# A change to a kernel

A Trainium2 kernel in Tile. Each change is traced through the code before it is run; then its result is given, and at the end why.

## The inputs

From the reference program:

~~~python
D_MODEL = 1024
BATCH = 1
SEQ = 512
DEPTH = 2
HEAD_DIM = 64
ROPE_DIMS = HEAD_DIM // 4
ROPE_THETA = 500000.0
Q_BLOCK = 128
CONV_W = 3
CONV_WIDTH = 512
DIFF_HEADS = 4
DIFF_V_DIM = 2 * HEAD_DIM
NSA_HEADS = 8
NSA_GROUPS = 2
NSA_HPG = NSA_HEADS // NSA_GROUPS
CMP_BLOCK = 32
CMP_STRIDE = 16
SEL_BLOCK = 64
SEL_TOPK = 16
N_LOCAL_SEL = 2
WINDOW = 512
PHI_HIDDEN = 128
BRANCH_WIDTH = 512
N_BRANCHES = 3
D_FF = 2816
ALPHA = (2 * DEPTH) ** 0.25
BETA = (8 * DEPTH) ** -0.25
LN_EPS = 1e-5
NEG = -1e30
BIG = 1e30
COL_SIZES = (CONV_WIDTH, CONV_WIDTH, CONV_WIDTH,
             DIFF_HEADS * 2 * HEAD_DIM, DIFF_HEADS * 2 * HEAD_DIM, DIFF_HEADS * DIFF_V_DIM,
             NSA_HEADS * HEAD_DIM, 6 * NSA_GROUPS * HEAD_DIM, N_BRANCHES * NSA_HEADS,
             N_BRANCHES * D_MODEL)
D_IN = sum(COL_SIZES)
SPLIT_POINTS = tuple(int(c) for c in np.cumsum(COL_SIZES)[:-1])
GRID_W = 64
CTX_LEN = 256
EPS = 1e-6
NEG_2 = -1e30
FOURIER_WIDTH = D_MODEL // 2
NA_KH = 8
def setup_inputs(seed=0):
    out = dict(first_inputs(seed))
    for name, value in second_inputs(seed + 1).items():
        if name != "x":
            out[name + "_2"] = value
    return out
def setup_inputs(seed=0):
    import zlib
    import numpy as np
    out = dict(_drawn_inputs(seed))
    spreads = {}
    factors = {'diff_lambda': 6.265,
     'diff_subln': 8.0,
     'nsa_cmp_pos': 7.435,
     'ffn_conv_b': 5.475,
     'ada_b_2': 2.976,
     'norm1_g_2': 8.0,
     'norm2_g_2': 6.324,
     'ev_q_norm_2': 8.0,
     'ev_k_norm_2': 8.0,
     'ev_sink_2': 8.0,
     'od_q_norm_2': 8.0,
     'od_k_norm_2': 8.0,
     'od_rel_bias_2': 25.041}
    for name, (base, spread) in spreads.items():
        noise = np.random.default_rng([zlib.crc32(name.encode()), seed]).standard_normal(out[name].shape)
        drawn = base * np.exp(spread * noise) if base else spread * noise
        out[name] = __import__('jax').numpy.asarray(drawn.astype(out[name].dtype))
    for name, factor in factors.items():
        out[name] = (out[name] * factor).astype(out[name].dtype)
    return out
~~~

## The kernel

This version passes the check below. Parts that the changes do not touch are left out, as marked.

~~~python
import math
from contextlib import ExitStack
import numpy as np
import concourse.bass as bass
import concourse.tile as tile
from concourse import mybir
F32 = mybir.dt.float32
F32R = mybir.dt.float32r
BF = mybir.dt.bfloat16
AF = mybir.ActivationFunctionType
OP = mybir.AluOpType
AX = mybir.AxisListType
D = 1024
SEQ = 512
NT = SEQ // 128
KT = D // 128
DEPTH = 2
# ... lines 18 to 21 left out
BIG = 3e38
FF = 2816
FFT = FF // 128
PARTS = ((0, 10), (10, 22))
PARTSX = ((0, 8), (8, 16), (16, 22))
PARTSC = ((0, 6), (6, 12), (12, 18), (18, 22))
WRAW = 4
# ... lines 29 to 43 stand in the diff
def raw(ap):
    return ap.bitcast(F32)
class Gen:
    def __init__(self, ctx, tc, t):
        self.nc, self.tc, self.t = tc.nc, tc, t
        p = lambda n, b, **k: ctx.enter_context(tc.tile_pool(name=n, bufs=b, **k))
        self.cp = p("consts", 1)
        self.wp = p("wraw", WRAW)
        self.hp = p("wsplit", WSPLIT)
        self.pp = p("psum", 4, space=bass.MemoryType.PSUM)
        self.dp = p("scratch", 1, space=bass.MemoryType.DRAM)
        self.fq, self.budget, self.todo = [], 0.0, None
        self.bg, self.credit, self.rate = None, 0.0, 0.0
        nc = self.nc
        self.ident = self.const("ident")
        self.mhalf = self.cp.tile([128, 1], F32, name="mhalf", tag="mhalf")
# ... lines 60 to 71 stand in the diff
        return self.tile("R", name, [128, 512], F32R)[:, :n]
    def half(self, new, name, n):
        if name in self.pending:
            return self.pending.pop(name)[:, 256:256 + n]
        self.pending[name] = s = new(name)
        return s[:, :n]
    def FH(self, name, n=256):
        return self.half(self.F, name, n)
    def RH(self, name, n=256):
        return self.half(self.R, name, n)
    def small(self, name, shape, dt=F32, bufs=3):
        return self.ph.tile(list(shape), dt, name=name, tag=name, bufs=bufs)
    def P(self, tag="A", name="ps"):
        return self.pp.tile([128, 512], F32, name=name, tag=tag)
    def const(self, name, dt=F32, pool=None):
        src = self.t["c_" + name]
        pool = pool or self.cp
        if dt is F32:
            b = pool.tile(list(src.shape), F32, name=name, tag=name)
            self.load(b, src)
            return b
        if name not in ("ident",):
            b = pool.tile(list(src.shape), F32, name=name, tag=name)
            self.load(b, src)
        else:
            b = self.ident
        o = pool.tile(list(src.shape), dt, name=name + "n", tag=name + "n")
        self.nc.vector.tensor_copy(o, b)
        return o
    def load(self, dst, src):
        return self.nc.sync.dma_start(dst, src)
    def later(self, gen):
        self.fq.append(gen)
    def fill(self, us):
        self.budget = min(self.budget + us, us)
        while self.budget > 0 and self.fq:
            try:
                self.budget -= next(self.fq[0])
            except StopIteration:
                self.fq.pop(0)
    def drain(self, gen=None):
        if gen is not None:
            for _ in gen:
                pass
# ... lines 116 to 121 stand in the diff
        r = self.wp.tile([128, 1024], F32, name="wr", tag="wr")[:, :n]
        self.load(r, src)
        if held:
            c = shape[2]
            h, l = ([self.R("w" + a, c) for _ in range(shape[1])] for a in "hl")
            for k in range(shape[1]):
# ... lines 128 to 130 left out
        h = self.hp.tile([128, 1024], F32R, name="wh", tag="wh")[:, :n]
        l = self.hp.tile([128, 1024], F32R, name="wl", tag="wl")[:, :n]
        nc.scalar.copy(h, r)
        nc.vector.tensor_sub(l, r, raw(h))
        if self.bg is not None:
            self.credit += self.rate
            while self.credit >= 1.0:
                self.credit -= 1.0
                next(self.bg, None)
        return tuple(a.rearrange("p (a b) -> p a b", b=shape[2]) for a in (h, l))
    def split(self, src, hi, lo, scale=None):
# ... lines 142 to 148 left out
    def split_r(self, src, name, scale=None):
        n = src.shape[-1]
        if n == 512:
            a, b = self.R(name + "h"), self.R(name + "l")
        else:
            t = self.R(name)
            a, b = t[:, :n], t[:, 256:256 + n]
        self.split(src, a, b, scale=scale)
        return a, b
    def mm3(self, out, lh, ll, rh, rl, start, stop):
        mm = self.nc.tensor.matmul
        mm(out, lh, rh, start=start, stop=False)
        mm(out, lh, rl, start=False, stop=False)
        mm(out, ll, rh, start=False, stop=stop)
    def gemm_a(self, src, op, kt, n=SEQ, tag="G"):
        h, l = self.weight(src, (128, kt, 128))
        ps = self.P(tag)[:, :n]
# ... lines 166 to 170 left out
    def gemms_a(self, srcs, op, n=SEQ, tag="G"):
        kt, hd = KT, HEAD
        ws = [self.weight(src, (128, kt, 128)) for src in srcs[:hd]]
        ps = [self.P(tag)[:, :n] for _ in range(hd)]
        for a in range(2):
            ts = slice(a * n // 2, (a + 1) * n // 2)
# ... lines 177 to 181 left out
        for src in srcs[hd:]:
            yield self.get(self.gemm_a(src, op, kt, n))
    def gemm_b(self, srcs, cols, op, nt, done, outer=1, tag="G", head=0, there=None):
        kt = sum(n for _, n in srcs)
        ps = [self.P(tag)[:, :cols] for _ in range(nt)]
        k0, held = 0, []
        def step(i, k, h, l):
            xh, xl = op(k)
            ts = slice(i * 128, i * 128 + 128)
# ... lines 191 to 201 left out
        for c, (src, n) in enumerate(srcs):
# ... lines 203 to 220 left out
    def pairs(self, w, toks, done, whole=False, tag="G"):
        nb = len(toks) // 2
        ps = [self.P(tag) for _ in range(nb)]
        ws = []
        for c in range(2):
# ... lines 226 to 230 left out
            for j, k in ([(j, k) for j in js for k in ks] if whole else [(j, k) for k in ks for j in js]):
                (s, i), (h, l) = toks[j], ws[k // 4]
                ts = slice(i * 128, i * 128 + 128)
# ... lines 234 to 244 left out
    def transposed(self, xn, st, i, perm=False, ab=None):
        nc = self.nc
        for hf in range(2):
# ... lines 248 to 267 left out
            else:
                ts = slice(i * 128, i * 128 + 128)
# ... lines 270 to 272 left out
        for hf in range(2):
# ... lines 274 to 277 left out
        e.tensor_scalar(out, src, scale, eps, op0=OP.mult, op1=OP.add)
        e.tensor_tensor(out, out, self.mhalf.to_broadcast(list(out.shape)), op=OP.pow)
# ... lines 280 to 296 left out
        for hf in range(2):
# ... lines 298 to 318 left out
    def heads_t(self, z, c, ident=None):
        ps = self.P()
        for i in range(len(z)):
            self.nc.tensor.transpose(ps[:, i * 128:i * 128 + 128], z[i][:, c:c + 128], ident or self.ident)
        return ps[:, :len(z) * 128]
    def stack(self, ps, e, key, scale=None):
# ... lines 325 to 328 left out
        new = self.R if n > 256 else self.RH
        def hi(dst):
            if scale is None:
                nc.scalar.copy(dst, ps[own])
            else:
                nc.scalar.activation(dst, ps[own], AF.Copy, scale=scale[own])
        def lo(dst, h):
            if scale is None:
                nc.vector.tensor_sub(dst, ps[own], raw(h))
            else:
                nc.vector.scalar_tensor_tensor(dst, ps[own], scale[own], raw(h), op0=OP.mult, op1=OP.subtract)
        a = new("stk", n)
        hi(a[lower])
        if not key:
            lo(a[upper], a[lower])
            return a
        hi(a[upper])
        b = self.low(n)
        lo(b[lower], a[lower])
# ... lines 348 to 354 stand in the diff
        self.turn[n] += 1
        return self.lows[n][(self.turn[n] - 1) % self.bufs["L"]]
    def scores(self, out, q, k, ks, stop=True):
        mm = self.nc.tensor.matmul
        mm(out, q, k[0][:, ks], start=True, stop=False)
        mm(out, q, k[1][:, ks], start=False, stop=stop)
    def new_e(self):
        a, b, c = self.F("ea"), self.F("eb"), self.FH("ec")
        return [a[:, 0:128], c, a[:, 128:512], b]
    def causal_exp(self, qa, k, sums, fill):
        nc = self.nc
        es = self.new_e()
        for i in (3, 2, 1, 0):
            n = 128 * (i + 1)
            ps = self.P()
            self.scores(ps[:, :n], qa[:, i * 128:i * 128 + 128], k, slice(0, n), False)
            nc.tensor.matmul(ps[:, n - 128:n], self.identb, self.cmask, start=False, stop=True)
            nm = self.small("nmax", [128, 1], bufs=6)
# ... lines 373 to 377 left out
    def causal_pt(self, es, fill):
        nc = self.nc
        hl, where = [], {}
        for b, blocks in enumerate(self.PB):
# ... lines 382 to 393 left out
    def fold(self, y, po, odd, view=None):
        nc = self.nc
        own, oth = (slice(0, 64), slice(64, 128))[::-1 if odd else 1]
        v = view or (lambda a: a)
        nc.scalar.copy(y[own], v(po[oth]))
        nc.vector.tensor_add(y[own], y[own], v(po[own]))
    def over_sums(self, y, rc, ident, view=None):
        n = rc.shape[1]
        rb = self.F("rb") if n == NT else self.FH("rb")
        self.nc.gpsimd.tensor_copy(rb.rearrange("p (a d) -> p a d", d=64),
                                   rc.rearrange("p i e -> p (i e)")[:, :, None].to_broadcast([128, 2 * n, 64]))
        ps = self.P()[:, :n * 128]
        for i in range(n):
            self.nc.tensor.transpose(ps[:, i * 128:i * 128 + 128], rb[:, i * 128:i * 128 + 128], ident)
        v = view or (lambda a: a)
        self.nc.vector.tensor_mul(y, y, v(ps))
    def scale_rows(self, e, f):
        self.nc.vector.tensor_scalar(e, e, f, None, op0=OP.mult)
    def mixer1(self, l, xs, xin, xout, first):
# ... lines 413 to 425 left out
        zc, vst = [None] * NT, [None] * NT
        zq = [None] * NT
# ... lines 428 to 448 left out
        ya, yb, yc = [], [], []
# ... lines 450 to 467 left out
        def branch(b, ys, first=False, last=False):
            if b == 0:
                ys = [self.split_r(y, "ya") for y in ys]
            for j in range(KT):
                if j % 2 == 0:
                    wh, wl = self.weight(t["w_branch"][l, b, j // 2], (128, 4, 256))
# ... lines 474 to 490 left out
        self.drain(diff_proj(0, zd, vd))
# ... lines 492 to 505 left out
        for h in range(4):
# ... lines 507 to 555 left out
            self.drain()
# ... lines 557 to 572 left out
                w = self.wp.tile([128, 1024], F32, name="wr", tag="wr")
# ... lines 574 to 586 left out
        ps = self.P()
        nc.tensor.matmul(ps[:, 0:64], w2[:, 0].rearrange("p a d -> p (a d)"), hid[0], start=True, stop=True)
        kc = self.small("kc", [128, 2, 2, 32], F32R, bufs=1)
# ... lines 590 to 647 left out
            def s1(h, m):
                kk = (ks, kw)[m]
                sums = self.small("nsum", [128, NT])
                es = self.causal_exp(qs[h], kk, sums, NF[0])
                nc.vector.reciprocal(sums, sums)
                nc.vector.tensor_mul(sums, sums, ga[:, :, g * 4 + h, 1 + m])
                return es, sums
            def s2(es, rc):
                for i in range(NT):
                    self.scale_rows(es[i], rc[:, i:i + 1])
                return self.causal_pt(es, NF[1])
# ... lines 659 to 684 left out
        self.drain()
        self.drain(branch(2, yc, last=True))
# ... lines 687 to 695 left out
        for hf in range(2):
# ... lines 697 to 704 left out
            self.drain(self.gemm_b([(t["w_o"][l, hf, c], 2) for c in range(4)], 512, lambda k: mg[k], NT, dn,
                                   outer=OUTER if hf else 1, tag="G" if hf else "A"))
        self.after_all()
    def ffn1(self, l, xin, parts, whole, mid=None):
# ... lines 709 to 720 left out
        for p, (f0, f1) in enumerate(parts):
# ... lines 722 to 725 left out
            for f in range(f0, f1):
                c2 = []
# ... lines 728 to 746 left out
            for hf in range(2):
# ... lines 748 to 758 left out
                if end and hf:
                    self.drain(self.bg)
                    self.bg = None
                self.drain(self.gemm_b([(t["ffn_w_down"][l, hf, f0 // 2 + c], 2) for c in range(nk // 2)], 512,
# ... lines 763 to 765 left out
    def ada(self, l):
        nc, t = self.nc, self.t
        cb = []
# ... lines 769 to 777 left out
        for m in range(48):
            w = self.small("adaw", [128, D], bufs=2)
            self.load(w, t["ada_w_2"][l, m])
            for s in range(2):
# ... lines 782 to 784 left out
                nc.vector.scalar_tensor_tensor(j, w, 1.0, cb[s], op0=OP.mult, op1=OP.mult,
                                               accum_out=acc[s][:, m:m + 1])
# ... lines 787 to 811 left out
        for hf in range(2):
# ... lines 813 to 819 left out
        self.nc.scalar.activation(j, x, AF.Square, scale=1 / 32, accum_out=ss[:, hf:hf + 1])
# ... lines 821 to 838 left out
    def normed(self, z, ps, n, scale=1.0, then=None, pool=False):
# ... lines 840 to 856 left out
    def after_all(self, then=None):
        f, self.todo = self.todo, then
        if f is not None:
            f()
    def rope2(self, z, i, nh, tab):
# ... lines 862 to 866 left out
        for b in range(2):
            for a in range(2):
                e.tensor_mul(t5[:, :, a, b], z5[:, :, a, 1 - b], s5[:, None, a, b].to_broadcast([128, nh, 16]))
        z3 = z.rearrange("p (h d) -> p h d", d=64)
        e.tensor_mul(z3, z3, tab[:, i, 0:1, :].to_broadcast([128, nh, 64]))
# ... lines 872 to 890 stand in the diff
                nc.tensor.transpose(ps[:, o * 128:o * 128 + 128], es[i][0][:, a * 128:a * 128 + 128], ident)
# ... lines 892 to 905 stand in the diff
        u = [[None] * nt for _ in range(2)]
        ux = [[self.xp.tile([128, nt, 512], F32R, name="xu", tag="X", bufs=4) for _ in range(2)]
              for _ in range(2)] if nt == NT else None
        for i in range(nt):
            for gp in range(2):
                ps = self.P("G")
                ts = slice(i * 128, i * 128 + 128)
                for g in range(2):
                    h, l = ff[gp * 2 + g]
                    self.mm3(ps[:, g * 256:g * 256 + 256], h[:, ts], l[:, ts], self.dftc[0], self.dftc[1], True, True)
# ... lines 916 to 918 left out
                else:
                    u[gp][i] = self.split_r(ps, "u")
                yield 2.0
        if not ux:
            ps = [self.P("G")[:, :n] for _ in range(4)]
            for cs in range(2):
                wh, wl = self.weight(dft[cs], (128, nt, n))
# ... lines 926 to 933 left out
        ps = [self.P("G") for _ in range(4)]
        hn, hk = n // 2, nt // 2
        for par in range(2):
            wh, wl = self.weight(dft[par], (128, 2 * hk, hn))
# ... lines 938 to 955 left out
    def gated(self, srcs, op, nt, x, hf, g, tag, outer, after):
        nc = self.nc
        def dn(i, ps):
            if x[i][hf] is None:
                x[i][hf] = self.F("x")
                self.load(x[i][hf], self.xd[i, :, hf])
            self.gate_add(x[i][hf], ps, g[hf])
            if after is not None:
                after(i, hf)
        yield from self.gemm_b(srcs, 512, op, nt, dn, outer=outer, tag=tag)
        if after is not None:
            self.after_all()
# ... lines 968 to 978 left out
    def swiglu(self, l, st, x, g, after, parts):
        nc, t = self.nc, self.t
        op = lambda k: (st.op(0, k), st.op(1, k))
        ctx = st.nt < NT
        for p, (f0, f1) in enumerate(parts):
# ... lines 984 to 996 left out
            last = p == len(parts) - 1
# ... lines 998 to 1022 left out
    def sinks(self):
        sink = self.small("sink", [128, 2, 8], bufs=1)
# ... lines 1025 to 1027 left out
    def even_q(self, st, tabs, zq):
        def done(i, ps):
            zq[i] = self.F("zq")
            self.normed(zq[i], ps, 8, 0.125, tabs and (lambda: self.rope2(zq[i], i, 8, tabs[0])))
# ... lines 1032 to 1035 left out
    def even_kv(self, sc, sx, tab):
        zk, vst = [], []
        def done(b, ps):
            z = self.FH("zk")
            p3 = ps.rearrange("p (a c) -> p a c", a=2)
            def then():
                for a in range(2):
                    self.rope2(z[:, a * 128:a * 128 + 128], b * 2 - 2 + a, 2, tab)
            self.normed(z, p3[:, :, 0:128], 4, 1.0, then if b else None)
            zk.extend((z[:, :128], z[:, 128:]))
            for a in range(2):
                v = self.RH("vst").rearrange("p (g a) -> p g a", g=2)
                self.split(p3[:, a, 128:256].rearrange("p (g d) -> p g d", g=2), v[:, :, 0:64], v[:, :, 64:128])
                vst.append(v)
        self.drain(self.pairs(self.t["ev_w_in_kv_2"], [(sc, i) for i in range(2)] + [(sx, i) for i in range(NT)],
# ... lines 1051 to 1068 left out
    def sink_sum(self, out, nm, sums, sink, h, n):
        nc = self.nc
        sk = self.small("wsk", [128, NT])[:, :n]
        nc.scalar.activation(sk, nm, AF.Exp, bias=sink[:, 0, h:h + 1])
        for s in sums:
            nc.vector.tensor_add(sk, sk, s)
        nc.vector.reciprocal(out, sk)
    def even(self, sc, sx, y):
        nc, t = self.nc, self.t
        gcol = self.small("gcol", [128, 2], bufs=1)
        self.load(gcol, t["ev_qkcol_2"])
        sink = self.sinks()
        tabs = self.gain_tabs()
        zqc, zq, catc, ff, fo = [], [], [None] * KT, ([], []), ([], [])
        self.drain(self.even_q(sc, None, zqc))
        zkc, zk, vc, vst = self.even_kv(sc, sx, tabs[1])
        fill = [self.even_q(sx, tabs, zq), self.even_f((sc, sx), ff), self.fourier(ff[0], 2, t["c_dft256"], fo[0]),
                self.fourier(ff[1], NT, t["c_dft512"], fo[1])]
        for g in fill:
# ... lines 1088 to 1094 stand in the diff
            nm = self.small("cxnm", [128, 2])
            nc.vector.tensor_reduce(nm, ps.rearrange("p (i k) -> p i k", i=2), axis=AX.X, op=OP.max, negate=True)
            nc.vector.tensor_tensor(nm, nm, sink[:, 1, h:h + 1].to_broadcast([128, 2]), op=OP.min)
            e = self.F("e")
            sm = self.small("cxsm", [128, 2])
# ... lines 1100 to 1142 stand in the diff
        self.drain(self.mix_out(0, 1, sc, y, catc, t["ev_w_out_2"]))
        self.drain()
        def rest():
            s2 = Stream(self, sc.pool, 2)
            yield from self.swiglu(0, sc, y, lambda: self.mod(0, 1, 5),
                                   lambda: self.normed_after(y, s2, (1, 1, 0)), PARTSC)
            out.append(s2)
        out = []
# ... lines 1151 to 1188 stand in the diff
            cat[k] = self.split_r(yx[:, k - 4] if k > 3 else fo[1][k], "cat")
        self.drain(self.mix_out(0, 0, sx, None, cat, t["ev_w_out_2"]))
        return out[0]
    def mix_out(self, l, s, st, x, cat, w):
        g = self.mod(l, s, 2)
        ss = [None] * st.nt
        st.new()
        order = (2, 3, 0, 1) if l == 0 else (0, 1, 2, 3)
        keep = x is not None
        x = x or [[self.F("x") for _ in range(2)] for _ in range(NT)]
        if not keep:
            for hf in range(2):
                for i in range(NT):
                    self.load(x[i][hf], self.xd[i, :, hf])
# ... lines 1203 to 1211 left out
        for hf in range(2):
# ... lines 1213 to 1215 left out
    def odd(self, sc, st):
        nc, t = self.nc, self.t
        gcol = self.small("gcol", [128, 2], bufs=1)
        self.load(gcol, t["od_qkcol_2"])
        nc.vector.tensor_scalar(gcol[:, 0:1], gcol[:, 0:1], -0.125, None, op0=OP.mult)
        cat = [None] * KT
        mbs = [self.small(f"nam{i}", [128, 3, 64, 8], bufs=1) for i in range(2)]
        for mb in mbs:
            nc.gpsimd.memset(mb[:, :, 32:], 0.0)
        def proj(gr, zq, zk, vx):
            toks = [(sc, i) for i in range(2)] + [(st, i) for i in range(NT)]
            def zdone(zs):
                def dn(b, ps):
                    z = self.F("z")
                    self.normed(z, ps, 8, pool=True)
                    zs.extend((z[:, :256], z[:, 256:]))
                return dn
            def vdone(b, ps):
                for a in range(2):
                    v = self.R("vs").rearrange("p (h a) -> p h a", h=4)
                    self.split(ps[:, a * 256:a * 256 + 256].rearrange("p (h d) -> p h d", h=4),
                               v[:, :, 0:64], v[:, :, 64:128])
                    vx.append(v)
            yield from self.pairs(t["od_w_in_k_2"][gr], toks, zdone(zk), gr == 0)
            yield from self.pairs(t["od_w_in_q_2"][gr], toks[2:], zdone(zq), gr == 0)
            yield from self.pairs(t["od_w_in_v_2"][gr], toks, vdone, gr == 0)
        w = t["od_w_out_2"]
        x = [[None] * 2 for _ in range(NT)]
# ... lines 1244 to 1261 stand in the diff
            self.after_all()
        def keep(i):
# ... lines 1264 to 1349 stand in the diff
        self.g, self.pool, self.nt, self.n = g, pool, nt, nt * 128
        self.new()
    def new(self):
        if self.nt == NT:
            self.xt = [[self.pool.tile([128, 4, SEQ], F32R, name="xq", tag="X", bufs=4) for _ in range(2)]
                       for _ in range(2)]
        else:
            self.xt = [self.pool.tile([128, KT, self.n], F32R, name="xq", tag="X", bufs=2) for _ in range(2)]
# ... lines 1358 to 1361 left out
def emit(ctx, tc, t):
    g = Gen(ctx, tc, t)
# ... lines 1364 to 1366 left out
    xp = g.xp = ctx.enter_context(tc.tile_pool(name="xt", bufs=4))
    sx = Stream(g, xp, NT)
    for l in range(DEPTH):
        with ExitStack() as c:
# ... lines 1371 to 1385 left out
            s2 = Stream(g, xp, NT)
# ... lines 1387 to 1396 left out
    def rows(n, nt, src):
        y = [[g.small(f"{n}{i}{h}", [128, 512], bufs=1) for h in range(2)] for i in range(nt)]
        for i in range(nt):
            for h in range(2):
                g.load(y[i][h], src[i, :, h])
        return y
    with ExitStack() as cc:
        x2 = cc.enter_context(tc.tile_pool(name="xc", bufs=2))
        with ExitStack() as c:
            g.phase(c, "ffn1", **FFN1B)
            sx, sc = Stream(g, xp, NT), Stream(g, x2, 2)
            def ctx_norm():
                for i in range(2):
                    y = [g.F("y") for _ in range(2)]
                    for h in range(2):
                        g.load(y[h], t["ctx_2"][i, :, h])
                    g.rms_mod(y, sc, i, (0, 1, 0))
            def after():
                return g.ln_rows("ln2", DEPTH - 1), lambda i, x: g.rms_mod(x, sx, i, (0, 0, 0))
            g.ffn1(DEPTH - 1, s2, PARTSX, after, ctx_norm)
        with ExitStack() as c:
            g.phase(c, "even", **EVEN)
# ... lines 1419 to 1425 stand in the diff
        with ExitStack() as c:
            g.phase(c, "effn", **FFN2)
            x = rows("x", NT, g.xd)
            s2 = Stream(g, xp, NT)
            def last():
                def keep(i):
                    for h in range(2):
                        g.load(g.xd[i, :, h], x[i][h])
                return g.normed_after(x, s2, (1, 0, 0), True, keep)
            g.drain(g.swiglu(0, sx, x, lambda: g.mod(0, 0, 5), last, PARTSX))
        with ExitStack() as c:
            g.phase(c, "odd", **ODD)
            g.rident = g.const("rident", pool=g.ph)
            g.namask = g.const("namask", pool=g.ph)
            g.odd(sc, s2)
    with ExitStack() as c:
        g.phase(c, "offn", **FFN2)
        x = rows("x", NT, g.xd)
        def last():
            def dn(i, hf):
                g.load(t["out"][i, :, hf], x[i][hf])
            return dn
        g.drain(g.swiglu(1, s2, x, lambda: g.mod(1, 0, 5), last, PARTSX))
# ... lines 1449 to 1455 left out
def const_arrays2():
# ... lines 1457 to 1466 left out
    for v, (q0, k0) in enumerate(((0, 0), (16, 8), (48, 32))):
        qc = q0 + 15 - q // 8
        c0 = np.clip(qc - 8, 0, 48)[:, None]
        kc = k0 + np.arange(32)[None]
# ... lines 1471 to 1504 left out
def form_a(w):
    L, K, M = w.shape
    return w.reshape(L, K // 128, 128, M // 128, 128).transpose(0, 3, 2, 1, 4).reshape(L, M // 128, 128, K)
def form_b(w, cols=512):
    L, K, N = w.shape
    return (w.reshape(L, K // 256, 2, 128, N // cols, cols).transpose(0, 4, 1, 3, 2, 5)
            .reshape(L, N // cols, K // 256, 128, 2 * cols))
def layout(inp):
    a = {k: np.asarray(v) for k, v in inp.items()}
    L = DEPTH
# ... lines 1515 to 1534 left out
    cb = a["ffn_conv_b"].reshape(L, 1, 2, FFT, 128)
# ... lines 1536 to 1586 left out
~~~

## The check

Each version is built for the chip and then run in the instruction-level simulator with its race detector on. The run must end, and the outputs must be finite and agree with the reference within bounds. A version can fail by a data race, a semaphore race, a deadlock, NaN or inf, wrong values, a read of memory that it has not written, or a refusal by the build. The simulator fills memory that was never written with NaN and refuses most reads of bytes that still belong to an earlier tile. Tile gives a tile its slot at its first write; tiles of one tag take their slots in the order in which the code first writes them, while other ready work may be reordered; a deadlock over slots is found when the kernel is built.

## Change 1, to the kernel above

~~~diff
--- before.py
+++ after.py
@@ -29,15 +29,16 @@
 WSPLIT = 3
 OUTER = 4
 HEAD = 3
+PAD = 16
 BG = (0.85, -6.0)
 DF = (1.3, 4.0, 1.3, 1.0)
 NF = (1.6, 1.2, 1.2)
-EF = (1.3, 1.3, 1.3)
-OF = (0.85, 0.85, 0.85)
+EF = 1.3
+OF = (1.05, 0.55)
 MIX1 = dict(F=26, R=28, L=4)
 FFN1 = dict(F=18, R=34)
 FFN1B = dict(F=17, R=28)
-CF = (2.0, 3.0)
+CF = 2.5
 EVEN = dict(F=21, R=25, L=2)
 FFN2 = dict(F=18, R=30)
 ODD = dict(F=18, R=23, L=4)
@@ -60,12 +61,15 @@
         nc.vector.memset(self.mhalf, -0.5)
         self.ones = self.cp.tile([128, 1], F32, name="ones", tag="ones")
         nc.vector.memset(self.ones, 1.0)
+        self.pad = self.cp.tile([128, PAD], F32, name="pad", tag="pad")
+        nc.gpsimd.memset(self.pad, 0.0)
     def phase(self, ctx, name, **bufs):
         self.bufs, self.pending = bufs, {}
+        self.sp = ctx.enter_context(self.tc.tile_pool(name=name + "s", bufs=1))
         self.ph = ctx.enter_context(self.tc.tile_pool(name=name, bufs=1))
         self.lows, self.turn = {}, {}
     def tile(self, tag, name, shape, dt=F32):
-        return self.ph.tile(list(shape), dt, name=name, tag=tag, bufs=self.bufs[tag])
+        return self.sp.tile(list(shape), dt, name=name, tag=tag, bufs=self.bufs[tag])
     def F(self, name, n=512):
         return self.tile("F", name, [128, 512])[:, :n]
     def R(self, name, n=512):
@@ -116,6 +120,16 @@
             return
         while self.fq:
             self.drain(self.fq.pop(0))
+    def weave(self, gens, us):
+        gens = [g for g in gens if g is not None]
+        while gens:
+            for g in list(gens):
+                try:
+                    next(g)
+                except StopIteration:
+                    gens.remove(g)
+                else:
+                    self.fill(us)
     def weight(self, src, shape, held=False):
         nc = self.nc
         n = int(np.prod(shape[1:]))
@@ -348,7 +362,8 @@
         return a, b
     def low(self, n):
         if n not in self.lows:
-            self.lows[n] = [self.small(f"low{n}_{i}", [128, n], F32R, bufs=1) for i in range(self.bufs["L"])]
+            self.lows[n] = [self.sp.tile([128, n], F32R, name=f"low{n}_{i}", tag=f"low{n}_{i}", bufs=1)
+                            for i in range(self.bufs["L"])]
             self.turn[n] = 0
             for t in self.lows[n]:
                 self.nc.gpsimd.memset(raw(t[64:128]), 0.0)
@@ -872,19 +887,21 @@
         e.tensor_add(z, z, t)
     WB = tuple(tuple(range(max(0, i - 1), min(NT, i + 2))) for i in range(NT))
     WP = (((0, 0), (0, 1), (3, 2), (3, 3)), ((1, 0), (1, 1), (1, 2)), ((2, 1), (2, 2), (2, 3)))
-    def window_av(self, es, ident, fill, vst, vctx):
+    def window_av(self, es, ident, vst, vctx, done):
         nc = self.nc
         po = self.P()
-        hl, where = [], {}
-        for cb in range(2):
+        last = None
+        def ctx(cb):
             p = self.P()
             for i in range(NT):
                 nc.tensor.transpose(p[:, i * 128:i * 128 + 128], es[i][1][:, cb * 128:cb * 128 + 128], ident)
             ph = self.split_r(p, "pt")
-            self.fill(fill)
-            for a in range(2):
-                nc.tensor.matmul(po, vctx[cb], ph[a], start=(cb == 0 and a == 0), stop=False)
-        for b, blocks in enumerate(self.WP):
+            def av():
+                for a in range(2):
+                    nc.tensor.matmul(po, vctx[cb], ph[a], start=(cb == 0 and a == 0), stop=False)
+            return av
+        def window(b):
+            blocks = self.WP[b]
             ps = self.P()
             for o, (kb, i) in enumerate(blocks):
                 a = self.WB[i].index(kb)
@@ -892,14 +909,23 @@
             n = 128 * len(blocks)
             h, l = self.R("pth", n), self.R("ptl", n)
             self.split(ps[:, :n], h, l)
-            self.fill(fill)
-            for kb in sorted({k for k, _ in blocks}):
-                qs = [i for k, i in blocks if k == kb]
-                o = blocks.index((kb, qs[0])) * 128
-                for a, p in enumerate((h, l)):
-                    nc.tensor.matmul(po[:, qs[0] * 128:qs[-1] * 128 + 128], vst[kb], p[:, o:o + len(qs) * 128],
-                                     start=False, stop=(b == 2 and a == 1))
-        return po
+            def av():
+                for kb in sorted({k for k, _ in blocks}):
+                    qs = [i for k, i in blocks if k == kb]
+                    o = blocks.index((kb, qs[0])) * 128
+                    for a, p in enumerate((h, l)):
+                        nc.tensor.matmul(po[:, qs[0] * 128:qs[-1] * 128 + 128], vst[kb], p[:, o:o + len(qs) * 128],
+                                         start=False, stop=(b == 2 and a == 1))
+            return av
+        for make, b in ((ctx, 0), (ctx, 1), (window, 0), (window, 1), (window, 2)):
+            av = make(b)
+            if last is not None:
+                last()
+            last = av
+            yield
+        last()
+        done(po)
+        yield
     def fourier(self, ff, nt, dft, out):
         nc = self.nc
         n = nt * 128
@@ -1088,7 +1114,7 @@
             self.later(g)
         kt_ = self.heads_t(zkc, 0)
         kc = [self.stack(kt_, g, True, gcol[:, 1:2]) for g in range(2)]
-        def c1(h, qs, rc):
+        def c1(h, qs, rc, es):
             ps = self.P()
             for i in range(2):
                 self.scores(ps[:, i * 256:i * 256 + 256], qs[:, i * 128:i * 128 + 128], kc[h // 4], slice(0, 256))
@@ -1100,43 +1126,44 @@
             for i in range(2):
                 nc.scalar.activation(e[:, i * 256:i * 256 + 256], ps[:, i * 256:i * 256 + 256], AF.Exp,
                                      bias=nm[:, i:i + 1], accum_out=sm[:, i:i + 1])
+            es.append(e)
             self.sink_sum(rc[:, :, h % 2], nm, [sm], sink, h, 2)
-            self.fill(CF[0])
-            return e
-        def c2(h, e, ya):
+            yield
+        def c2(h, es, ya):
+            e = es[0]
             ps = self.P()
             for cb in range(2):
                 for i in range(2):
                     nc.tensor.transpose(ps[:, cb * 256 + i * 128:cb * 256 + i * 128 + 128],
                                         e[:, i * 256 + cb * 128:i * 256 + cb * 128 + 128], self.ident)
             ph, pl = self.split_r(ps, "pt")
-            self.fill(CF[1])
+            yield
             po = self.P()[:, :256]
             for cb in range(2):
                 for a, p_ in enumerate((ph, pl)):
                     nc.tensor.matmul(po, vc[cb][:, h // 4], p_[:, cb * 256:cb * 256 + 256],
                                      start=cb == 0 and a == 0, stop=cb == 1 and a == 1)
             self.fold(ya, po, h % 2)
-        def heads(z, scale, new, s1, s2, cat):
-            qs, ya, rc, prev = {}, {}, {}, None
+        def heads(z, scale, new, s1, s2, cat, us):
+            qs, ya, rc, es = {}, {}, {}, {}
             for h in range(9):
+                j = h // 2
                 if h < 8:
                     if h % 2 == 0:
                         qt = self.heads_t(z, h * 64)
                         for e in range(2):
                             qs[h + e] = self.stack(qt, e, False, scale)
-                        ya[h // 2] = new(h // 2)
-                        rc[h // 2] = self.small(f"rcp{len(z)}", [128, len(z), 2])
-                    es = s1(h, qs[h], rc[h // 2])
-                if prev is not None:
-                    j = (h - 1) // 2
-                    s2(h - 1, prev, ya[j])
-                    if h % 2 == 0:
-                        self.over_sums(ya[j], rc[j], self.ident)
-                        if cat is not None:
-                            cat[4 + j] = self.split_r(ya[j], "cat")
-                prev = es
-        heads(zqc, gcol[:, 0:1], lambda j: self.FH("ya"), c1, c2, catc)
+                        ya[j] = new(j)
+                        rc[j] = self.small(f"rcp{len(z)}", [128, len(z), 2])
+                    es[h] = []
+                self.weave([s2(h - 1, es.pop(h - 1), ya[(h - 1) // 2]) if h else None,
+                            s1(h, qs[h], rc[j], es[h]) if h < 8 else None], us)
+                if h and h % 2 == 0:
+                    j -= 1
+                    self.over_sums(ya[j], rc[j], self.ident)
+                    if cat is not None:
+                        cat[4 + j] = self.split_r(ya[j], "cat")
+        heads(zqc, gcol[:, 0:1], lambda j: self.FH("ya"), c1, c2, catc, CF)
         for g in fill[:3]:
             self.drain(g)
         catc[0:4] = fo[0]
@@ -1151,38 +1178,48 @@
         self.later(rest())
         kt_ = self.heads_t(zk, 0)
         kx = [self.stack(kt_, g, True) for g in range(2)]
-        def s1(h, qs, rc):
+        def s1(h, qs, rc, es):
             g = h // 4
-            es, nms = [], self.small("wnm", [128, NT, 4])
+            nms = self.small("wnm", [128, NT, 4])
             sums = self.small("wsum", [128, NT, 2])
             nc.vector.tensor_copy(nms[:, :, 2], sink[:, 1, h:h + 1].to_broadcast([128, NT]))
+            nc.gpsimd.memset(sums, 0.0)
             for i in range(NT):
                 ql = qs[:, i * 128:i * 128 + 128]
                 k0, n = self.WB[i][0] * 128, len(self.WB[i]) * 128
-                pw, pc = self.P(), self.P()
+                one = n == 256
+                pw = self.P()
+                pc = pw[:, 256:512] if one else self.P()[:, :256]
                 self.scores(pw[:, :n], ql, kx[g], slice(k0, k0 + n), False)
                 if i > 0:
                     nc.tensor.matmul(pw[:, :128], self.identb, self.wmask, start=False, stop=i == NT - 1)
                 if i < NT - 1:
                     nc.tensor.matmul(pw[:, n - 128:n], self.identb, self.cmask, start=False, stop=True)
-                self.scores(pc[:, :256], ql, kc[g], slice(0, 256))
-                nc.vector.tensor_reduce(nms[:, i, 0:1], pw[:, :n], axis=AX.X, op=OP.max, negate=True)
-                nc.vector.tensor_reduce(nms[:, i, 1:2], pc[:, :256], axis=AX.X, op=OP.max, negate=True)
-                nc.vector.tensor_reduce(nms[:, i, 3:4], nms[:, i, 0:3], axis=AX.X, op=OP.min)
-                ew, ec = self.F("ew", n), self.FH("ec")
-                nc.scalar.activation(ew, pw[:, :n], AF.Exp, bias=nms[:, i, 3:4], accum_out=sums[:, i, 0:1])
-                nc.scalar.activation(ec, pc[:, :256], AF.Exp, bias=nms[:, i, 3:4], accum_out=sums[:, i, 1:2])
-                es.append((ew, ec))
-                self.fill(EF[0])
-            self.sink_sum(rc[:, :, h % 2], nms[:, :, 3], [sums[:, :, 0], sums[:, :, 1]], sink, h, NT)
-            return es
+                self.scores(pc, ql, kc[g], slice(0, 256))
+                nm = nms[:, i, 3:4]
+                if one:
+                    nc.vector.tensor_reduce(nms[:, i, 0:1], pw, axis=AX.X, op=OP.max, negate=True)
+                    nc.vector.tensor_tensor(nm, nms[:, i, 0:1], nms[:, i, 2:3], op=OP.min)
+                    e = self.F("ew")
+                    nc.scalar.activation(e, pw, AF.Exp, bias=nm, accum_out=sums[:, i, 0:1])
+                    es.append((e[:, :256], e[:, 256:]))
+                else:
+                    nc.vector.tensor_reduce(nms[:, i, 0:1], pw[:, :n], axis=AX.X, op=OP.max, negate=True)
+                    nc.vector.tensor_reduce(nms[:, i, 1:2], pc, axis=AX.X, op=OP.max, negate=True)
+                    nc.vector.tensor_reduce(nm, nms[:, i, 0:3], axis=AX.X, op=OP.min)
+                    ew, ec = self.F("ew", n), self.FH("ec")
+                    nc.scalar.activation(ew, pw[:, :n], AF.Exp, bias=nm, accum_out=sums[:, i, 0:1])
+                    nc.scalar.activation(ec, pc, AF.Exp, bias=nm, accum_out=sums[:, i, 1:2])
+                    es.append((ew, ec))
+                if i == NT - 1:
+                    self.sink_sum(rc[:, :, h % 2], nms[:, :, 3], [sums[:, :, 0], sums[:, :, 1]], sink, h, NT)
+                yield
         def s2(h, es, ya):
             g = h // 4
-            po = self.window_av(es, self.ident, EF[1], [v[:, g] for v in vst], [v[:, g] for v in vc])
-            self.fold(ya, po, h % 2)
-            self.fill(EF[2])
+            return self.window_av(es, self.ident, [v[:, g] for v in vst], [v[:, g] for v in vc],
+                                  lambda po: self.fold(ya, po, h % 2))
         yx = self.xp.tile([128, 4, SEQ], F32, name="yx", tag="X", bufs=4)
-        heads(zq, None, lambda j: yx[:, j], s1, s2, None)
+        heads(zq, None, lambda j: yx[:, j], s1, s2, None, EF)
         self.drain()
         cat = [None] * KT
         for k in (4, 5, 6, 7, 0, 1, 2, 3):
@@ -1244,18 +1281,20 @@
         def out_part():
             g.extend(self.mod(1, 0, 2))
             for hf in range(2):
-                yield from self.gated([(w[hf, c], 2) for c in range(3)], lambda k: cat[k], NT, x, hf, g, "G", 1, None)
-            ws.extend(self.weight(w[hf, 3], (128, 2, 512)) for hf in range(2))
+                yield from self.gated([(w[hf, c], 2) for c in range(2)], lambda k: cat[k], NT, x, hf, g, "G", 1, None)
+            for hf in range(2):
+                ws.append([self.weight(w[hf, 2], (128, 2, 512), True), self.weight(w[hf, 3], (128, 2, 512))])
         def out_end():
             st.new()
             after = self.normed_after(x, st, (1, 0, 1), False, keep)
             for i in range(NT):
                 for hf in range(2):
                     ps = self.P("G")
-                    for kk in range(2):
-                        ts = slice(i * 128, i * 128 + 128)
-                        self.mm3(ps, cat[6 + kk][0][:, ts], cat[6 + kk][1][:, ts], ws[hf][0][:, kk], ws[hf][1][:, kk],
-                                 kk == 0, kk == 1)
+                    ts = slice(i * 128, i * 128 + 128)
+                    (h2, l2), (h3, l3) = ws[hf]
+                    for k, (wh, wl) in enumerate(((h2[0], l2[0]), (h2[1], l2[1]), (h3[:, 0], l3[:, 0]),
+                                                  (h3[:, 1], l3[:, 1]))):
+                        self.mm3(ps, cat[4 + k][0][:, ts], cat[4 + k][1][:, ts], wh, wl, k == 0, k == 3)
                         yield 0.65
                     self.gate_add(x[i][hf], ps, g[hf])
                     after(i, hf)
@@ -1264,86 +1303,86 @@
             for hf in range(2):
                 self.load(self.xd[i, :, hf], x[i][hf])
         g, ws = [], []
+        def stacks(zq, zk, hp):
+            qt = self.heads_t(zq, hp * 128, self.rident)
+            q2 = [self.stack(qt, e, False, gcol[:, 0:1]) for e in range(2)]
+            kt_ = self.heads_t(zk[2:], hp * 128)
+            k2 = [self.stack(kt_, e, True, gcol[:, 1:2]) for e in range(2)]
+            kt_ = self.heads_t(zk[:2], hp * 128)
+            c2 = [self.stack(kt_, e, True, gcol[:, 1:2]) for e in range(2)]
+            return [(q2[e], k2[e], c2[e]) for e in range(2)]
+        def s1(h, stk, rc, es):
+            qs, kx, kc = stk
+            bias = self.small("nab", [128, 3, 256], bufs=2)
+            src = t["od_rel_bias_2"][h]
+            for v in range(3):
+                self.load(bias[:, v, :249], bass.AP(tensor=src.tensor, offset=src.offset + (16, 8, 0)[v],
+                                                    ap=[[1, 16], [31, 8], [1, 249]]))
+            mb = mbs[h % 2]
+            nc.gpsimd.tensor_sub(mb[:, :, 0:31], self.namask[:, :, 0:31],
+                                 bias[:, :, 0:248].rearrange("p v (r c) -> p v c r", c=31))
+            nc.gpsimd.tensor_sub(mb[:, :, 31], self.namask[:, :, 31], bias[:, :, 31:249:31])
+            sums = self.small("osum", [128, NT, 2])
+            nc.gpsimd.memset(sums, 0.0)
+            for i in range(NT):
+                ql = qs[:, i * 128:i * 128 + 128]
+                k0 = (0, 64, 192, 256)[i]
+                ps = self.P()
+                self.scores(ps[:, :256], ql, kx, slice(k0, k0 + 256))
+                self.scores(ps[:, 256:], ql, kc, slice(0, 256))
+                nm = self.small("onm", [128, 1], bufs=6)
+                nc.vector.tensor_tensor_reduce(out=ps, in0=ps, in1=mb[:, (0, 1, 1, 2)[i]].rearrange("p c r -> p (c r)"),
+                                               op0=OP.add, op1=OP.min, scale=1.0, scalar=BIG, accum_out=nm)
+                if i in (0, 3):
+                    e = self.F("ew")
+                    nc.scalar.activation(e, ps, AF.Exp, bias=nm, scale=-1.0, accum_out=sums[:, i, 0:1])
+                    es.append((e[:, :256], e[:, 256:]))
+                else:
+                    ew, ec = self.F("ew", 384), self.FH("ec")
+                    nc.gpsimd.memset(ew[:, 0:64], 0.0)
+                    nc.gpsimd.memset(ew[:, 320:384], 0.0)
+                    nc.scalar.activation(ew[:, 64:320], ps[:, :256], AF.Exp, bias=nm, scale=-1.0,
+                                         accum_out=sums[:, i, 0:1])
+                    nc.scalar.activation(ec, ps[:, 256:], AF.Exp, bias=nm, scale=-1.0,
+                                         accum_out=sums[:, i, 1:2])
+                    es.append((ew, ec))
+                if i == NT - 1:
+                    nc.vector.tensor_add(sums[:, :, 0], sums[:, :, 0], sums[:, :, 1])
+                    nc.vector.reciprocal(rc[:, :, h % 2], sums[:, :, 0])
+                yield
+        def s2(h, es, vx, y):
+            hl = h % 4
+            return self.window_av(es, self.rident, [v[:, hl] for v in vx[2:]], [v[:, hl] for v in vx[:2]],
+                                  lambda po: self.fold(y.rearrange("p (r c) -> p r c", r=8), po, h % 2,
+                                                       lambda a: a.rearrange("p (c r) -> p r c", r=8)))
+        def over(j):
+            self.over_sums(y[j].rearrange("p (r c) -> p r c", r=8), rc[j], self.rident,
+                           lambda a: a.rearrange("p (c r) -> p r c", r=8))
+            cat[j] = self.split_r(y[j], "cat")
         new = lambda: ([], [], [])
         nxt = new()
         self.drain(proj(0, *nxt))
-        for gr in range(4):
-            zq, zk, vx = nxt
-            nxt = new()
-            self.later(proj(gr + 1, *nxt) if gr < 3 else out_part())
-            st_ = {}
-            def stacks(hp):
-                qt = self.heads_t(zq, hp * 128, self.rident)
-                q2 = [self.stack(qt, e, False, gcol[:, 0:1]) for e in range(2)]
-                kt_ = self.heads_t(zk[2:], hp * 128)
-                k2 = [self.stack(kt_, e, True, gcol[:, 1:2]) for e in range(2)]
-                kt_ = self.heads_t(zk[:2], hp * 128)
-                c2 = [self.stack(kt_, e, True, gcol[:, 1:2]) for e in range(2)]
-                for e in range(2):
-                    st_[hp * 2 + e] = q2[e], k2[e], c2[e]
-            def s1(hl, rc):
-                h = gr * 4 + hl
-                qs, kx, kc = st_[hl]
-                bias = self.small("nab", [128, 3, 256], bufs=2)
-                src = t["od_rel_bias_2"][h]
-                for v in range(3):
-                    self.load(bias[:, v, :249], bass.AP(tensor=src.tensor, offset=src.offset + (16, 8, 0)[v],
-                                                        ap=[[1, 16], [31, 8], [1, 249]]))
-                mb = mbs[hl % 2]
-                nc.gpsimd.tensor_sub(mb[:, :, 0:31], self.namask[:, :, 0:31],
-                                     bias[:, :, 0:248].rearrange("p v (r c) -> p v c r", c=31))
-                nc.gpsimd.tensor_sub(mb[:, :, 31], self.namask[:, :, 31], bias[:, :, 31:249:31])
-                es = []
-                sums = self.small("osum", [128, NT, 2])
-                nc.gpsimd.memset(sums, 0.0)
-                for i in range(NT):
-                    ql = qs[:, i * 128:i * 128 + 128]
-                    k0 = (0, 64, 192, 256)[i]
-                    ps = self.P()
-                    self.scores(ps[:, :256], ql, kx, slice(k0, k0 + 256))
-                    self.scores(ps[:, 256:], ql, kc, slice(0, 256))
-                    nm = self.small("onm", [128, 1], bufs=6)
-                    nc.vector.tensor_tensor_reduce(out=ps, in0=ps, in1=mb[:, (0, 1, 1, 2)[i]].rearrange("p c r -> p (c r)"),
-                                                   op0=OP.add, op1=OP.min, scale=1.0, scalar=BIG, accum_out=nm)
-                    if i in (0, 3):
-                        e = self.F("ew")
-                        nc.scalar.activation(e, ps, AF.Exp, bias=nm, scale=-1.0, accum_out=sums[:, i, 0:1])
-                        es.append((e[:, :256], e[:, 256:]))
-                    else:
-                        ew, ec = self.F("ew", 384), self.FH("ec")
-                        nc.gpsimd.memset(ew[:, 0:64], 0.0)
-                        nc.gpsimd.memset(ew[:, 320:384], 0.0)
-                        nc.scalar.activation(ew[:, 64:320], ps[:, :256], AF.Exp, bias=nm, scale=-1.0,
-                                             accum_out=sums[:, i, 0:1])
-                        nc.scalar.activation(ec, ps[:, 256:], AF.Exp, bias=nm, scale=-1.0,
-                                             accum_out=sums[:, i, 1:2])
-                        es.append((ew, ec))
-                    self.fill(OF[0])
-                nc.vector.tensor_add(sums[:, :, 0], sums[:, :, 0], sums[:, :, 1])
-                nc.vector.reciprocal(rc[:, :, hl % 2], sums[:, :, 0])
-                return es
-            def s2(hl, es, y):
-                po = self.window_av(es, self.rident, OF[1], [v[:, hl] for v in vx[2:]], [v[:, hl] for v in vx[:2]])
-                self.fold(y.rearrange("p (r c) -> p r c", r=8), po, hl % 2,
-                          lambda a: a.rearrange("p (c r) -> p r c", r=8))
-                self.fill(OF[2])
-            y, rc, prev = {}, {}, None
-            for hl in range(5):
-                if hl < 4:
-                    if hl % 2 == 0:
-                        stacks(hl // 2)
-                        y[hl // 2] = self.F("ya")
-                        rc[hl // 2] = self.small("orc", [128, NT, 2])
-                    es = s1(hl, rc[hl // 2])
-                if prev is not None:
-                    j = (hl - 1) // 2
-                    s2(hl - 1, prev, y[j])
-                    if hl % 2 == 0:
-                        self.over_sums(y[j].rearrange("p (r c) -> p r c", r=8), rc[j], self.rident,
-                                       lambda a: a.rearrange("p (c r) -> p r c", r=8))
-                        cat[gr * 2 + j] = self.split_r(y[j], "cat")
-                prev = es
-            self.drain()
+        stk, y, rc, es, vs = {}, {}, {}, {}, {}
+        av = lambda h: s2(h, es.pop(h), vs.pop(h), y[h // 2])
+        for h in range(17):
+            gr, hl = divmod(h, 4)
+            if h and hl == 0:
+                self.weave([av(h - 1)], OF[gr == 4])
+                over(h // 2 - 1)
+            if h < 16:
+                if hl == 0:
+                    self.drain()
+                    (zq, zk, vx), nxt = nxt, new()
+                    self.later(proj(gr + 1, *nxt) if gr < 3 else out_part())
+                if h % 2 == 0:
+                    stk[h], stk[h + 1] = stacks(zq, zk, hl // 2)
+                    y[h // 2] = self.F("ya")
+                    rc[h // 2] = self.small("orc", [128, NT, 2])
+                es[h], vs[h] = [], vx
+                self.weave([av(h - 1) if hl else None, s1(h, stk.pop(h), rc[h // 2], es[h])], OF[gr == 3])
+                if hl == 2:
+                    over(h // 2 - 1)
+        self.drain()
         self.drain(out_end())
 class Stream:
     def __init__(self, g, pool, nt):
@@ -1419,7 +1458,8 @@
             y = rows("y", 2, t["ctx_2"])
             g.rope2t = g.const("rope2t", pool=g.ph)
             g.wmask = g.const("wmask", BF, pool=g.ph)
-            w = g.const("dftc", pool=g.ph)
+            w = g.F("dftc", 256)
+            g.load(w, t["c_dftc"])
             g.dftc = [g.small(f"dftc{i}", [128, 256], F32R, bufs=1) for i in range(2)]
             g.split(w, *g.dftc)
             sc = g.even(sc, sx, y)
~~~

### Trace

1. The hunks in order.
- Constants: `PAD`, scalar `EF` and `CF`, and `OF = (1.05, 0.55)`.
- `Gen.__init__`: a [128,16] fp32 `pad` in the constants pool, 64 bytes per partition.
- `phase`/`tile`/`low`: tags F and R (from `tile`) and the `low` tiles move to a second pool `sp`, with the same buffer counts.
- `weave`: steps several generators round-robin, with a `fill` after each yield.
- `window_av`: becomes a generator that holds back each stage's matmuls by one stage. It uses P tag A, with R `pt`/`pth`/`ptl`.
- - `c1`, `c2`: generators, with the exp tiles handed over in `es[h]`.
- Even `s1`/`s2`: for n = 256 both score blocks share one bank and one F tile.
- Odd: `out_part` takes two chunks instead of three, `ws` holds chunks 2 and 3, and the head loop is flattened to 17 trips.
- `dftc`: its source is staged in an F slot.

2. Pad and pools. `nc.gpsimd.memset(self.pad, 0.0)` writes SBUF, which is legal for GpSimd, and no printed line reads it. `sp` and `ph` enter the same ExitStack, so they leave in reverse order. Tag counts do not change. The phase that gains a staging F tile drops a [128,256] constant from `ph`. Growth is 64 bytes plus rounding, so no sum is needed.

3. `dftc`. `g.F("dftc", 256)` is written by `g.load(w, t["c_dftc"])` before `g.split(w, *g.dftc)` reads it. The tiles `dftc0` and `dftc1` stay in `ph`. Nothing reads the F tile afterwards, so its slot returns.

4. Even `heads`, by hand.
- h=0: stacks for heads 0 and 1, then `es[0] = []`. The weave runs `[None, s1(0)]`, and None is filtered out.
- h=1: `s2(0, es.pop(0), ya[0])` beside s1(1). `es[0]` was completed by the previous weave.
- h=2: j=1 and `rc[1]` is new. After the weave `j -= 1` gives `over_sums(ya[0], rc[0])`, and both heads of pair 0 are folded.
- h=8: the conditional stops `qs[8]` and `rc[4]` from being evaluated, s2(7) uses `ya[3]`, and `over_sums` takes pair 3.
- `rcp` has three buffers and two are live.

In the context branch `c2` reads `es[0]` on its first step, one weave after `es.append(e)`. The indices hold.

5. Shared bank for i=0 and i=3. Does `self.scores(pc, ...)` with start=True damage the window half? The Trainium skill's PSUM page says the first matmul of a group clears written-bits over the whole 2 KiB bank, not data. A later accumulating matmul on the first half would then overwrite.
- i=0: `pw[:, :256]` is scored and `cmask` is added at 128:256, both before `pc`.
- i=3: `WB[3]=(2,3)`, n=256, and `wmask` is added at 0:128, also before `pc`.

Within `pc` the second product lands on bits that its own first product set. No window accumulation follows, so the data survive. The bank is exactly 512 fp32.

6. Statistics. In the `one` case `nms[:, i, 1]` is never written. Who reads it? The combining reduction over `nms[:, i, 0:3]` runs only in the else branch. The `one` branch takes the min of columns 0 and 2, and column 2 is filled from the sink. `sink_sum` reads column 3, written for every i. `sums[:, i, 1]` is zeroed by the GpSimd memset and read only then. Each VectorE instruction has at most one PSUM input. The views `e[:, :256]` and `e[:, 256:]` match the transposes' extents: two window blocks and two context blocks.

7. `window_av` run: make ctx0; make ctx1, then ctx0's matmuls; window0, then ctx1's; window1, then window0's; window2, then window1's; last, window2's, then `done(po)`. The closures bind `ph`, `h`, `l`, `blocks` per call, so none sees a later stage. The start=True matmul is still the first into `po`. `po` has its own bank, so interleaved scores do not clear its bits.

8. PSUM slots, tag A, 4 banks. `po` first writes after ctx1's transposes and lives until the fold. Scores of head h add `pw` and `pc`, and a stage adds one `p`. The exps that free `pw` need F slots. Those come from the transposes of `es[h-1]`, which need only one A bank at a time. `po` plus two blocked score banks leaves one for them. F use per even head is 1 + 2 + 1 + 1 = 5, against six before. No cycle appears.

9. R slots in the odd phase (23), tightest at group 3. At h=12: cat 0..5 are 12, `vx` 6, and stacks 2+2 plus one shared context tile 5, making 23. At h=13, after head 12's scores, stacks hold 3, so 21; `pt` of ctx0 makes 23. ctx1's `pt` asks for two more before the line `last()`. Is that a deadlock? ctx0's matmuls depend on `pt0`, `vx` and `po`, not on `pt1`. `po` sits behind ctx1's transposes in tag A, and those need no R slot. They can therefore run first and free two slots. The count of 25 is code order only, and no wait cycle follows.

10. Next group's `vs` tiles, six R, while head 11 is finished at h=12. Cat 0..4 hold 10, the current `vx` up to 6 and `pt` 2. At mm3 cost 0.32 for 256 columns the projection is about 16·8·0.32 = 41 µs. The fills give 40·1.05 = 42, so `vs` arrives at the last steps, where most of the old `vx` is already free. The costs that `pairs` yields are left out, so this placement cannot be proved; it remains the open risk.

11. Held weights. `ws` adds 2·2·2 = 8 R. It is emitted after both gated passes, so cat 0..3 (8 R) are finished. Cat 4..6 (6), `vx` (6) and 8 make 20, and `pt` brings 22. Cat 7 comes after `vx` is free. Plain weights hold 2 of 3 `wh`/`wl` slots, as before. The held return statement is left out. The use `h2[0]` fits the lists built under `if held:`.

12. Odd indices.
- h=4: `av(3)`, `over(1)`, drain, then new `zq, zk, vx`; `vs[3]` kept the old `vx`.
- h=6: `over(2)` after av(5).
- h=12: `over(5)` precedes `later(out_part())`, which reads only cat 0..3.
- h=16: `av(15)`, `over(7)`, then `out_end` with `cat[4 + k]` against chunks 2 and 3. All eight k are covered once per half.

F slots in group 3: the last of hf 0's four `x` tiles comes at roughly fill 19, after the last `zq`/`zk` stacks at h=14. Then 4 + 10 + 2 + 1 = 17 of 18.

13. Weighing. No operand is illegal, no read precedes its write, and the arithmetic is unchanged. The only failure left open is a slot deadlock in the odd phase from the prefetch's timing (step 10), which the fill rate appears to place safely. The riskiest new access is the second start=True in the shared bank. It is closed by `self.scores(pc, ql, kc[g], slice(0, 256))` standing after both mask matmuls. The forecast is a pass.

Verdict before the run: it passes the check (chance of passing: 80 in 100).

### Result

The version deadlocked.

~~~text
DeadlockException: Deadlock detected!
Tile wh_29368 (needed by I-29370, InstTensorCopy from kernel.py::147) is waiting for a slot of tag 'wh' (without tag= or offset=, a tile's tag is its name) of pool 'wsplit' (bufs=3); all of that tag's slots are held by wh_29048, wh_29189, wh_29352.
Tile wr_29695 (needed by I-29696, InstDMACopy from kernel.py::106) is waiting for a slot of tag 'wr' (without tag= or offset=, a tile's tag is its name) of pool 'wraw' (bufs=4); all of that tag's slots are held by wr_29340, wr_29356, wr_29366, wr_29689.
Tile pth_28947 (needed by I-28949, InstTensorCopy from kernel.py::158) is waiting for a slot of tag 'R' of pool 'odds' (bufs=23); all of that tag's slots are held by cath_26193, cath_26557, cath_27224, cath_27591, cath_28252, cath_28619, catl_26194, catl_26558, catl_27225, catl_27592, catl_28253, catl_28620, stk_28910, stk_28913, stk_28921, stk_28925, stk_28932, vs_28626, vs_28629, vs_28632, vs_28635, vs_28638, vs_28641.
Tile ps_29045 (needed by I-29094, InstMatmult from kernel.py::174) is waiting for a slot of tag 'G' of pool 'psum' (bufs=4); all of that tag's slots are held by ps_28704, ps_29042, ps_29043, ps_29044.
If the tiles on a line above must be live at the same time, raise bufs= for their tag or give some of them another tag.
  line 1623, in kernel: with tile.TileContext(nc) as tc, ExitStack() as ctx:
~~~

## Trying a fix

The R line of the message holds cat 0..5 (12), six `vs` and five `stk`: 23 of 23. Step 9 counted h=12 and h=13, but not h=14. There `stacks` has just written five tiles, and `weave` first steps `av(13)`, whose ctx0 asks for `pth_28947`. Only head 14's scores free two `stk` tiles. From i=1 on their PSUM tiles stand in tag A behind `po`, whose first matmul needs that `pt`. That is the cycle, set off by putting `av` beside `s1` in one weave. The G, wh and wr lines look like followers, likely through `x` tiles ordered after head 14's exps. At h=15 the sum repeats: cat 14, `vs` 6, `stk` 3. So for both heads all scores are put before the first `pt`; more R buffers would need unproven SBUF space.

~~~diff
--- before.py
+++ after.py
@@ -1380,5 +1380,7 @@
                     rc[h // 2] = self.small("orc", [128, NT, 2])
                 es[h], vs[h] = [], vx
-                self.weave([av(h - 1) if hl else None, s1(h, stk.pop(h), rc[h // 2], es[h])], OF[gr == 3])
+                a, s = [av(h - 1)] if hl else [], [s1(h, stk.pop(h), rc[h // 2], es[h])]
+                for gens in ((s, a) if h > 13 else (a + s,)):
+                    self.weave(gens, OF[gr == 3])
                 if hl == 2:
                     over(h // 2 - 1)
~~~

At h=14 the scores leave three `stk`: 12+6+3+2 = 23. Cat 6 then also makes 23. At h=15 the scores free all `stk`: 20+2 = 22; a second `pt` pair can wait for the first. Two heads of exps now overlap fully in F: 10, plus four `x`, two `mod` and `ya`, at least 17 of 18. Fill counts stay equal, so the held weights should still follow cat 0..3. Left-out costs and a hidden later fault remain the risk; a pass is likely. Chance of passing: 77 in 100.

The patched version passed the check.

The run confirms that scores before values clears the deadlock and shows no second fault; the patched version was not run on a chip. It cures the fault for the check, and gives up the interleave of `av(13)` with `s1(14)` and of `av(14)` with `s1(15)`. All other weaves stay. No run tested the h=15 half alone, so its need rests on the count. The link to the G, wh and wr lines remains a reading of left-out code.

## Why change 1 failed

The deciding rule comes from the stated check: a tile takes its slot at its first write, and tiles of one tag are first written in code order. Free room behind a blocked first write therefore does not help. The kernel before the change was protected because it ran the whole of `s1` before `s2(hl - 1, ...)`, so a query and a key stack had left R before the first `pt`.

On a chip. The build stops while the instructions are being ordered, so no program exists and nothing reaches a chip.

On a chip. The build stops while the instructions are being ordered, so no program exists and nothing reaches a chip.

The trace in hindsight. Step 9 ran its count for h=12 and h=13 only; its 23, 21 and 23 there are right. It did not count the second pair, so its "no wait cycle follows" holds for h=13 but is false for the phase. Step 8 had already noted that `po` is first written after ctx1's transposes. Its "No cycle appears" rests on the even phase's F count and was not joined to R in the odd phase.

Step 11 took cat 0..3 as finished for the moment when the held weights are written, and did not ask about the weaves before it. The second half's `ps_29042` is numbered after `pth_28947`, so at the start of h=14 they were still held.

Step 10 placed the last group's `vs` tiles in the last fills. All six are numbered after `catl_28620`, so they were made by the drain after `over(5)`. Step 12 visited group 3 at h=14 and counted only F. Step 13 therefore left open only the `vs` prefetch of step 10, which is not what the message reports. The patched version keeps the change's pools, generators and fill rates, and differs only in the order inside the last two pairings.

To carry over. When a change interleaves the previous head's value stage with the next head's scores, count each tag's slots at the start of every weave, the last pair's included, with any new stacks already allocated. Then ask whether any holder can leave before the first tile of the stage that now comes first.
